# Finer-grained Q-evacuation waits in the attention score matmuls, earlier third activation load, and removal of two semaphores

A Trainium2 kernel in raw Bass, reviewed for correctness before it was run.

## The reference

~~~python
import jax, jax.numpy as jnp
from jax import lax
import numpy as np
D_MODEL = 1024
BATCH = 1
SEQ = 1024
DEPTH = 1
DEC_BATCH = 1
DEC_SEQ = 64
PAST_LEN = 512
CHUNK = 64
GMLP_CHUNK = 128
GMLP_WIDTH = 1024
GMLP_GROUPS = 8
GMLP_GROUP_DIM = GMLP_WIDTH // GMLP_GROUPS
N_HEADS = 16
N_KV_HEADS = 4
GQA_GROUP = N_HEADS // N_KV_HEADS
HEAD_DIM = 64
ATTN_WIDTH = N_HEADS * HEAD_DIM
KV_WIDTH = N_KV_HEADS * HEAD_DIM
WINDOW = 128
WIN_CHUNKS = WINDOW // CHUNK
D_FF = 2816
CONV_W = 3
EPS = 1e-6
NEG_INF = -1e30
SPLITS = [GMLP_WIDTH, 2 * GMLP_WIDTH, 2 * GMLP_WIDTH + ATTN_WIDTH,
          2 * GMLP_WIDTH + ATTN_WIDTH + KV_WIDTH, 2 * GMLP_WIDTH + ATTN_WIDTH + 2 * KV_WIDTH]
IN_COLS = 2 * GMLP_WIDTH + ATTN_WIDTH + 2 * KV_WIDTH + 2 * D_MODEL
kernel_name = 'hybrid_gmlp_swa_convffn_stream_step'
def rms_norm(x, g):
    xf = x.astype(jnp.float32)
    y = xf * lax.rsqrt(jnp.mean(xf * xf, axis=-1, keepdims=True) + EPS)
    return (y * g.astype(jnp.float32)).astype(x.dtype)
def layer_norm(x, g, b):
    xf = x.astype(jnp.float32)
    mu = jnp.mean(xf, axis=-1, keepdims=True)
    xc = xf - mu
    y = xc * lax.rsqrt(jnp.mean(xc * xc, axis=-1, keepdims=True) + EPS)
    return (y * g.astype(jnp.float32) + b.astype(jnp.float32)).astype(x.dtype)
def alibi_slopes():
    return jnp.exp2(-8.0 * jnp.arange(1, N_HEADS + 1, dtype=jnp.float32) / N_HEADS)
def gmlp_spatial(u, vn, w_s, b_s):
    B, S, _ = u.shape
    L = min(S, GMLP_CHUNK)
    nc = S // L
    idx = jnp.arange(L)
    mask = (idx[None, :] // CHUNK) <= (idx[:, None] // CHUNK)
    w = w_s[:, :L, :L] * mask[None].astype(w_s.dtype)
    vg = vn.reshape(B, nc, L, GMLP_GROUPS, GMLP_GROUP_DIM)
    s = jnp.einsum('gts,bnsgc->bntgc', w, vg) + b_s[:, :L].T[None, None, :, :, None]
    return u * s.reshape(B, S, GMLP_WIDTH)
def sink_attend(qc, kb, vb, dist, valid, sinks):
    s = jnp.einsum('bnqhgd,bnshd->bnhgqs', qc, kb).astype(jnp.float32) * (HEAD_DIM ** -0.5)
    slopes = alibi_slopes().reshape(N_KV_HEADS, GQA_GROUP, 1, 1)
    s = jnp.where(valid, s - slopes * dist.astype(jnp.float32), NEG_INF)
    sink = sinks.astype(jnp.float32).reshape(N_KV_HEADS, GQA_GROUP, 1, 1)
    m = jnp.maximum(jnp.max(s, axis=-1, keepdims=True), sink)
    e = jnp.exp(s - m)
    p = e / (jnp.sum(e, axis=-1, keepdims=True) + jnp.exp(sink - m))
    return jnp.einsum('bnhgqs,bnshd->bnqhgd', p.astype(vb.dtype), vb)
def swa_prompt(q, k, v, sinks):
    B, S = q.shape[0], q.shape[1]
    nc = S // CHUNK
    nb = WIN_CHUNKS + 1
    pad = ((0, 0), (WINDOW, 0), (0, 0), (0, 0))
    kc = jnp.pad(k, pad).reshape(B, nc + WIN_CHUNKS, CHUNK, N_KV_HEADS, HEAD_DIM)
    vc = jnp.pad(v, pad).reshape(B, nc + WIN_CHUNKS, CHUNK, N_KV_HEADS, HEAD_DIM)
    kb = jnp.concatenate([kc[:, i:i + nc] for i in range(nb)], axis=2)
    vb = jnp.concatenate([vc[:, i:i + nc] for i in range(nb)], axis=2)
    qc = q.reshape(B, nc, CHUNK, N_KV_HEADS, GQA_GROUP, HEAD_DIM)
    qi = jnp.arange(CHUNK)
    kj = jnp.arange(nb * CHUNK)
    dist = jnp.abs(qi[:, None] + WINDOW - kj[None, :])
    kpos = jnp.arange(nc)[:, None] * CHUNK - WINDOW + kj[None, :]
    valid = (kpos >= 0)[None, :, None, None, None, :]
    o = sink_attend(qc, kb, vb, dist, valid, sinks)
    return o.reshape(B, S, ATTN_WIDTH)
def swa_sample(q, k, v, cache_k, cache_v, sinks):
    B, n = q.shape[0], q.shape[1]
    w = cache_k.shape[1]
    kb = jnp.concatenate([cache_k, k], axis=1)[:, None]
    vb = jnp.concatenate([cache_v, v], axis=1)[:, None]
    qc = q.reshape(B, 1, n, N_KV_HEADS, GQA_GROUP, HEAD_DIM)
    dist = jnp.abs(jnp.arange(n)[:, None] + w - jnp.arange(w + n)[None, :])
    valid = jnp.ones((w + n,), dtype=bool)
    o = sink_attend(qc, kb, vb, dist, valid, sinks)
    return o.reshape(B, n, ATTN_WIDTH)
def conv_ffn(h, w_up, w_conv, b_conv, w_down, conv_state):
    B, S, _ = h.shape
    up = h @ w_up
    a, val = jnp.split(up, 2, axis=-1)
    hist = jnp.zeros((B, CONV_W - 1, D_FF), a.dtype) if conv_state is None else conv_state
    a_ext = jnp.concatenate([hist, a], axis=1)
    c = b_conv + sum(w_conv[i] * a_ext[:, i:i + S] for i in range(CONV_W))
    out = (jax.nn.gelu(c) * val) @ w_down
    return out, a_ext[:, -(CONV_W - 1):]
def trunk(x, params, caches):
    (ln_mix_g, w_in, ln_v_g, ln_v_b, w_s, b_s, attn_sinks, w_pa, w_pb, w_o,
     ln_ffn_g, w_up, w_conv, b_conv, w_down, ln_final_g) = params
    B, S, _ = x.shape
    new_k, new_v, new_conv, new_gv = [], [], [], []
    for l in range(DEPTH):
        h = rms_norm(x, ln_mix_g[l])
        proj = h @ w_in[l]
        u, vg, q, k, v, gates = jnp.split(proj, SPLITS, axis=-1)
        vn = layer_norm(jax.nn.gelu(vg), ln_v_g[l], ln_v_b[l])
        a_out = gmlp_spatial(jax.nn.gelu(u), vn, w_s[l], b_s[l])
        q = q.reshape(B, S, N_HEADS, HEAD_DIM)
        k = k.reshape(B, S, N_KV_HEADS, HEAD_DIM)
        v = v.reshape(B, S, N_KV_HEADS, HEAD_DIM)
        if caches is None:
            b_out = swa_prompt(q, k, v, attn_sinks[l])
            keep = min(WINDOW, S)
            new_k.append(k[:, S - keep:])
            new_v.append(v[:, S - keep:])
            conv_state = None
        else:
            b_out = swa_sample(q, k, v, caches[0][l], caches[1][l], attn_sinks[l])
            new_k.append(k)
            new_v.append(v)
            new_gv.append(vn)
            conv_state = caches[2][l]
        gate_a, gate_b = jnp.split(jax.nn.sigmoid(gates), 2, axis=-1)
        merged = gate_a * (a_out @ w_pa[l]) + gate_b * (b_out @ w_pb[l])
        x = x + merged @ w_o[l]
        f, conv_new = conv_ffn(rms_norm(x, ln_ffn_g[l]), w_up[l], w_conv[l], b_conv[l], w_down[l], conv_state)
        new_conv.append(conv_new)
        x = x + f
    y = rms_norm(x, ln_final_g)
    gv = jnp.stack(new_gv) if caches is not None else None
    return y, jnp.stack(new_k), jnp.stack(new_v), jnp.stack(new_conv), gv
def setup_inputs(seed: int = 0) -> dict:
    key = jax.random.key(seed)
    ks = jax.random.split(key, 24)
    f32 = jnp.float32
    rows = min(WINDOW, PAST_LEN)
    nrm = lambda k, shape, s: jax.random.normal(k, shape, f32) * s
    return {
        'x_prompt': nrm(ks[0], (BATCH, SEQ, D_MODEL), 1.0),
        'x_sample': nrm(ks[1], (DEC_BATCH, DEC_SEQ, D_MODEL), 1.0),
        'cache_k': nrm(ks[2], (DEPTH, DEC_BATCH, rows, N_KV_HEADS, HEAD_DIM), 1.0),
        'cache_v': nrm(ks[3], (DEPTH, DEC_BATCH, rows, N_KV_HEADS, HEAD_DIM), 1.0),
        'cache_conv': nrm(ks[4], (DEPTH, DEC_BATCH, CONV_W - 1, D_FF), 1.0),
        'ln_mix_g': 1.0 + nrm(ks[5], (DEPTH, D_MODEL), 0.02),
        'w_in': nrm(ks[6], (DEPTH, D_MODEL, IN_COLS), D_MODEL ** -0.5),
        'ln_v_g': 1.0 + nrm(ks[7], (DEPTH, GMLP_WIDTH), 0.02),
        'ln_v_b': nrm(ks[8], (DEPTH, GMLP_WIDTH), 0.02),
        'w_s': nrm(ks[9], (DEPTH, GMLP_GROUPS, GMLP_CHUNK, GMLP_CHUNK), GMLP_CHUNK ** -0.5),
        'b_s': 1.0 + nrm(ks[10], (DEPTH, GMLP_GROUPS, GMLP_CHUNK), 0.1),
        'attn_sinks': nrm(ks[11], (DEPTH, N_HEADS), 0.5),
        'w_pa': nrm(ks[12], (DEPTH, GMLP_WIDTH, D_MODEL), GMLP_WIDTH ** -0.5),
        'w_pb': nrm(ks[13], (DEPTH, ATTN_WIDTH, D_MODEL), ATTN_WIDTH ** -0.5),
        'w_o': nrm(ks[14], (DEPTH, D_MODEL, D_MODEL), D_MODEL ** -0.5),
        'ln_ffn_g': 1.0 + nrm(ks[15], (DEPTH, D_MODEL), 0.02),
        'w_up': nrm(ks[16], (DEPTH, D_MODEL, 2 * D_FF), D_MODEL ** -0.5),
        'w_conv': nrm(ks[17], (DEPTH, CONV_W, D_FF), CONV_W ** -0.5),
        'b_conv': nrm(ks[18], (DEPTH, D_FF), 0.02),
        'w_down': nrm(ks[19], (DEPTH, D_FF, D_MODEL), D_FF ** -0.5),
        'ln_final_g': 1.0 + nrm(ks[20], (D_MODEL,), 0.02),
    }
def reference(x_prompt, x_sample, cache_k, cache_v, cache_conv, ln_mix_g, w_in, ln_v_g, ln_v_b,
              w_s, b_s, attn_sinks, w_pa, w_pb, w_o, ln_ffn_g, w_up, w_conv, b_conv, w_down, ln_final_g):
    params = (ln_mix_g, w_in, ln_v_g, ln_v_b, w_s, b_s, attn_sinks, w_pa, w_pb, w_o,
              ln_ffn_g, w_up, w_conv, b_conv, w_down, ln_final_g)
    y_prompt, new_k_prompt, new_v_prompt, new_conv_prompt, _ = trunk(x_prompt, params, None)
    y_sample, new_k_sample, new_v_sample, new_conv_sample, new_gmlp_v_sample = trunk(
        x_sample, params, (cache_k, cache_v, cache_conv))
    return (y_prompt, y_sample, new_k_prompt, new_v_prompt, new_conv_prompt,
            new_k_sample, new_v_sample, new_conv_sample, new_gmlp_v_sample)
_drawn_inputs = setup_inputs
def setup_inputs(seed=0):
    import zlib
    import numpy as np
    out = dict(_drawn_inputs(seed))
    spreads = {}
    factors = {'ln_v_g': 8.113,
     'ln_v_b': 8.52,
     'attn_sinks': 4.075,
     'ln_ffn_g': 2.765,
     'b_conv': 5.543,
     'ln_final_g': 25.41,
     'cache_k': 3.927,
     'cache_v': 2.922,
     'b_s': 2.706}
    for name, (base, spread) in spreads.items():
        noise = np.random.default_rng([zlib.crc32(name.encode()), seed]).standard_normal(out[name].shape)
        drawn = base * np.exp(spread * noise) if base else spread * noise
        out[name] = __import__('jax').numpy.asarray(drawn.astype(out[name].dtype))
    for name, factor in factors.items():
        out[name] = (out[name] * factor).astype(out[name].dtype)
    return out
~~~

## The kernel before

This version passed the check below.

Parts that the change does not touch are left out, as marked.

~~~python
from contextlib import ExitStack, contextmanager
import concourse.bass as bass
from concourse import mybir
F32 = mybir.dt.float32
F32R = mybir.dt.float32r
ALU = mybir.AluOpType
ACT = mybir.ActivationFunctionType
P = 128
D = 1024
KT = D // P
SEQ, DEC = 1024, 64
T = SEQ + DEC
NT = SEQ // P + 1
CACHE = 128
HEADS, KVH, HD = 16, 4, 64
FF = 2816
FT = FF // P
EPS = 1e-6
FFN_GROUP = 8
FAR = 2.56e32
NB = 364
U0, VG0, Q0, K0, GA0, GB0 = 0, 1024, 2048, 3072, 3584, 4608
EXT = T + 4
SAMP = SEQ + 4
ATT_TILE = 48
# ... lines 26 to 37 left out
MIX = (["act", "act"], ["act", "group", "act", "group"], 3, ["group", "group"])
GATE = (["act", "act"], ["act", "act"], KT // 2 - 2, ["act", "act"])
ATT = ([], ["act", "act", "group", "group"], (2, 2), [])
FFN = (["dve"] * 4, ["dve", "dve", "group"] * 2, FT // 2 - 1,
       ["group", "group"])
class Count:
# ... lines 44 to 53 left out
    def block(self, kind):
        for _ in range(4 if kind == "group" else 1):
            self.tile(kind)
        self.add("block")
    def tile(self, kind):
        self.add(("freed", "act" if kind == "act" else "dve", self.slot("tile")))
        self.add("tile")
    @contextmanager
# ... lines 62 to 84 left out
def program(nc, x_prompt, x_sample, cache_k, cache_v, cache_conv, ln_mix_g, w_in, ln_v_g, ln_v_b, w_s, b_s,
# ... lines 86 to 88 left out
    with ExitStack() as ctx:
        def sem(name):
            return ctx.enter_context(nc.semaphore(name))
# ... lines 92 to 146 left out
        r_v = [r_a[0], r_t[1]]
        wraw = put(r_v, "wraw", [P, KT, 256])
        wide_hi = put(r_v, "wide_hi", [P, 2, KT, 256], F32R)
        wide_lo = put(r_v, "wide_lo", [P, 2, KT, 256], F32R)
        ws_raw = put(r_v, "ws_raw", [P, KT, P])
        lnv_g = put(r_v, "lnv_g", [P, D])
        lnv_b = put(r_v, "lnv_b", [P, D])
        ws_t = put(r_v, "ws_t", [P, KT, P])
        bs = put(r_v, "bs", [P, KT, P])
        tab_rows = put(r_v, "tab_rows", [P, 2, P])
        xt_b = put(r_v, "xt_b", [P, 2, D])
        r_kw = again(r_g)
        kv_raw = put(r_kw, "kv_raw", [P, KT, 256])
        k_pair = (put(r_kw, "k_hi", [P, KT, 256], F32R), put(r_kw, "k_lo", [P, KT, 256], F32R))
        r_vw = again(r_a)
        v_pair = (put(r_vw, "v_hi", [P, KT, 256], F32R), put(r_vw, "v_lo", [P, KT, 256], F32R))
        acc = put(r_a, "acc", [P, KT, T])
        grp = put(r_g, "grp", [P, 2, T])
        grp_hi = put(r_g, "grp_hi", [P, 2, T], F32R)
        grp_lo = put(r_g, "grp_lo", [P, 2, T], F32R)
        xt2 = put(again(r_g), "xt2", [P, 2, D], at=2 * T * 4)
        gate = put(r_t, "gate", [P, 2, T])
        m1 = put(again(r_t), "m1", [P, 2, T])
        r_k = again(r_s)
        k_t = put(r_k, "k_t", [P, 2, T + CACHE])
        v_tok = put(r_k, "v_tok", [P, NT + 1, 256])
        k_now = put(r_k, "k_now", [P, T + CACHE])
        v_now = put(r_k, "v_now", [P, NT + 1, P])
        bias_now = put(r_k, "bias_now", [P, 4, 256])
        dist = put(r_k, "dist", [P, 256])
        r_t2 = again(r_t)
        sc_sb = put(r_t2, "sc_sb", [P, 3, 4, 256])
        pt_sb = put(r_t2, "pt_sb", [P, 2, 4, P])
        k_tok = put(again(r_t), "k_tok", [P, 3, 256], at=2 * T * 4)
        xres = put(again(r_s), "xres", [P, KT, T])
        r_f = again(r_a)
        a_ext = put(r_f, "a_ext", [P, 2, EXT])
        conv = put(r_f, "conv", [P, 2, EXT])
        sq = put(r_f, "sq", [P, 2, T])
        r_n = again(r_t)
        rb = put(r_n, "rb", [P, T])
        ssum = put(r_n, "ssum", [P, T], at=2 * T * 4)
        r_y = again(r_t)
        fin_g = put(r_y, "fin_g", [P, D], at=T * 4)
        r_y2 = again(r_a)
        y_sb = put(r_y2, "y_sb", [P, 4, D])
        y_junk = put(r_y2, "y_junk", [P, D])
        conv_rows = put(r_y2, "conv_rows", [2 * FT, 2, P])
        pset = [ctx.enter_context(nc.psum_tensor(f"pset{i}", [P, 3, 512], F32)) for i in range(2)]
        pex = ctx.enter_context(nc.psum_tensor("pex", [P, 2, 512], F32))
        s_ident = sem("s_ident")
        s_tab_in = sem("s_tab_in")
        s_row_in = sem("s_row_in")
        s_tab_t = sem("s_tab_t")
        s_tab = sem("s_tab")
        s_ws_t = sem("s_ws_t")
        s_ws = sem("s_ws")
        s_dist = sem("s_dist")
        s_distf = sem("s_distf")
        s_x_in = [sem(f"s_x_in{i}") for i in range(4)]
        s_sq = sem("s_sq")
        s_var = sem("s_var")
        s_rstd = sem("s_rstd")
        s_xn = sem("s_xn")
        s_xnt = sem("s_xnt")
        s_h_hi = sem("s_h_hi")
        s_h = sem("s_h")
        s_wide_in = sem("s_wide_in")
        s_kv_w = sem("s_kv_w")
        s_wide_hi = sem("s_wide_hi")
        s_wide = sem("s_wide")
        s_vt = sem("s_vt")
        s_vt_free = sem("s_vt_free")
        s_ln = sem("s_ln")
        s_ln_mv = sem("s_ln_mv")
        s_ln_v = sem("s_ln_v")
        s_ln_r = sem("s_ln_r")
        s_ln_a = sem("s_ln_a")
        s_vn = sem("s_vn")
        s_mixed = sem("s_mixed")
        s_s = sem("s_s")
        s_out = sem("s_out")
        s_vnout = sem("s_vnout")
        s_load = [sem(f"s_load{i}") for i in range(2)]
        s_w_hi = sem("s_w_hi")
        s_w = sem("s_w")
        s_tile = sem("s_tile")
        s_freed = {("freed", e, s): sem(f"s_freed_{e}{s}") for e in ("act", "dve") for s in range(2)}
        s_zero = sem("s_zero")
        s_prod = sem("s_prod")
        s_grp_hi = sem("s_grp_hi")
        s_grp = sem("s_grp")
        s_m1 = sem("s_m1")
        s_spill = sem("s_spill")
        s_ktr = sem("s_ktr")
        s_kt = sem("s_kt")
        s_cache = sem("s_cache")
        s_kv_out = sem("s_kv_out")
        s_now = sem("s_now")
        s_bias = sem("s_bias")
        s_q = sem("s_q")
        s_sc = sem("s_sc")
        s_smax = sem("s_smax")
        s_neg = sem("s_neg")
        s_exp = sem("s_exp")
        s_den = sem("s_den")
        s_p = sem("s_p")
        s_ptr = sem("s_ptr")
        s_pt = sem("s_pt")
        s_o = sem("s_o")
        s_b_hi = sem("s_b_hi")
        s_b = sem("s_b")
        s_x2_in = [sem(f"s_x2_in{i}") for i in range(2)]
        s_x2t = sem("s_x2t")
        s_x2 = sem("s_x2")
        s_m1_in = [sem(f"s_m1_in{i}") for i in range(2)]
        s_gb = sem("s_gb")
        s_sq2 = sem("s_sq2")
        s_ssum = sem("s_ssum")
        s_ms = sem("s_ms")
        s_r0 = sem("s_r0")
        s_r1 = sem("s_r1")
        s_r2 = sem("s_r2")
        s_rb = sem("s_rb")
        s_h2_hi = sem("s_h2_hi")
        s_h2 = sem("s_h2")
        s_up = sem("s_up")
        s_gr = sem("s_gr")
        s_zext = sem("s_zext")
        s_hist = sem("s_hist")
        s_c0 = sem("s_c0")
        s_c1 = sem("s_c1")
        s_conv = sem("s_conv")
        s_gelu = sem("s_gelu")
        s_tail = sem("s_tail")
        s_tail_t = sem("s_tail_t")
        s_tail_r = sem("s_tail_r")
        s_yt = sem("s_yt")
        s_ysq = sem("s_ysq")
        s_yv = sem("s_yv")
        s_yr = sem("s_yr")
        s_y = sem("s_y")
        s_y_out = [sem(f"s_y_out{i}") for i in range(4)]
        s_fin_g = sem("s_fin_g")
        def k_tiles(w):
            return w[0].rearrange("(k p) c -> p k c", p=P)
        w_in_v, w_up_v = k_tiles(w_in), k_tiles(w_up)
        w_pb_v = w_pb[0].rearrange("(h r) c -> r h c", r=HD)
        def token_rows(n):
            return x_prompt[0, n * P:(n + 1) * P, :] if n < NT - 1 else x_sample[0]
        def x_slot(n):
            return (xt_a, xt_b)[n % 4 // 2][0:rows_of(n), n % 2, :]
        def v_bank(n):
            return (pex[:, 0], pex[:, 1], pset[1][:, 2])[n % 3]
        def halves(t):
            return t[:, 0:2 * NB].rearrange("p (b n) -> p b n", b=2), t[:, 2 * NB:T]
        def pieces(s):
            return pset[s][:, 0:2, 0:NB], pset[s][:, 2, 0:T - 2 * NB]
        def row128(v):
            return v.rearrange("(a n) -> a n", a=1).broadcast_to([P, v.shape[0]])
        block = ctx.enter_context(nc.Block())
        @block.sync
        def _(sp):
            def wide(w, c0):
                if w:
                    sp.wait_ge(s_wide, w)
                sp.dma_start(wraw[:], w_in_v[:, :, bass.ds(c0, 256)]).then_inc(s_wide_in, 16)
            def load_x(n):
                if n >= 4:
                    sp.wait_ge(s_xn, n - 3)
                sp.dma_start(x_slot(n), token_rows(n)).then_inc(s_x_in[n % 4], 16)
            load_x(0)
            sp.dma_start(mix_g[:], row128(ln_mix_g[0])).then_inc(s_row_in, 16)
            load_x(1)
            wide(0, VG0)
            for n in range(2, NT):
                load_x(n)
            sp.dma_start(tab_rows[0:3 * FT, 0, :], w_conv[0].rearrange("i (f p) -> (i f) p", p=P)).then_inc(s_tab_in, 16)
            sp.dma_start(tab_rows[3 * FT:5 * FT, 0, :], cache_conv[0, 0].rearrange("i (f p) -> (i f) p", p=P)).then_inc(s_tab_in, 16)
            sp.dma_start(tab_rows[0:FT, 1, :], b_conv[0].rearrange("(f p) -> f p", p=P)).then_inc(s_tab_in, 16)
            sp.dma_start(tab_rows[FT:FT + KT, 1, :], ln_ffn_g[0].rearrange("(f p) -> f p", p=P)).then_inc(s_tab_in, 16)
            sp.dma_start(ws_raw[:], w_s[0].rearrange("g t s -> t g s")).then_inc(s_tab_in, 16)
            wide(1, VG0 + 256)
            sp.dma_start(lnv_g[:], row128(ln_v_g[0])).then_inc(s_row_in, 16)
            sp.dma_start(lnv_b[:], row128(ln_v_b[0])).then_inc(s_row_in, 16)
            sp.dma_start(bs[:], b_s.rearrange("a g t -> a (g t)").broadcast_to([P, D])).then_inc(s_row_in, 16)
            sp.dma_start(sinks[:], attn_sinks.broadcast_to([P, HEADS])).then_inc(s_row_in, 16)
            for w in range(2, 4):
                wide(w, VG0 + 256 * w)
            c = Count()
            def load(srcs):
                s = c.slot()
                if c.v.get("block", 0) >= 2 or c.rate:
                    sp.wait_ge(s_w, c.get("block") - 1)
                else:
                    sp.wait_ge(s_h, NT)
                for place, src in srcs:
                    sp.dma_start(place(raw[:, s, :]), src).then_inc(s_load[s], 16)
            def part(h, k):
                return lambda slot: slot[64 * h:64 * h + 64].rearrange("p (k c) -> p k c", k=k)
            def proj(view, c0):
                load([(part(h, KT), view[64 * h:64 * h + 64, :, bass.ds(c0, P)]) for h in range(2)])
            def group(w, j, b):
                view = k_tiles(w)
                load([(part(h, 2), view[64 * h:64 * h + 64, bass.ds(2 * j, 2), 512 * b:512 * b + 512])
                      for h in range(2)])
            def load_m1(m, k):
                if not isinstance(m, int):
                    sp.wait_ge(s_prod, m + (KT - 1))
                sp.dma_start(m1[:, k, :], m1_spill[bass.ds(m, 1)].rearrange("a p t -> (a p) t"))\
                  .then_inc(s_m1_in[k], 16)
            def load_residual():
                sp.wait_ge(s_tile, c.get("tile") - 1)
                for n in range(NT):
                    if n == 2:
                        for k in range(2):
                            load_m1(k, k)
                    if n >= 2:
                        sp.wait_ge(s_x2t, n - 1)
                    sp.dma_start(xt2[0:rows_of(n), n % 2, :], token_rows(n)).then_inc(s_x2_in[n % 2], 16)
            def mix(c0, w, with_m1, early=()):
                pro, body, reps, epi = MIX
                for k in range(2):
                    proj(w_in_v, c0 + P * k)
                    if k == 1 and with_m1:
                        load_residual()
                    c.block(pro[k])
                with c.loop(sp, reps, body) as i:
                    for k in range(2):
                        if with_m1:
# ... lines 377 to 395 left out
            with c.loop(sp, ATT[2], ATT[1]) as (pair, half):
# ... lines 397 to 401 left out
                for b in range(2):
                    load([(part(h, 2), w_pb_v[:, bass.ds(pair * 8 + half * 2 + 4 * h, 2), 512 * b:512 * b + 512])
                          for h in range(2)])
                    c.block("group")
            mix(GB0, w_o, True)
            pro, body, reps, epi = FFN
            for k in range(2):
# ... lines 409 to 427 left out
            for n in range(NT):
                sp.wait_ge(s_y, n + 1)
                dst = y_prompt[0, n * P:(n + 1) * P, :] if n < NT - 1 else y_sample[0]
                sp.dma_start(dst, y_sb[0:rows_of(n), n % 4, :]).then_inc(s_y_out[n % 4], 16)
            sp.wait_ge(s_out, 32)
            for k in range(4):
# ... lines 434 to 438 left out
        def _(pool):
# ... lines 440 to 497 left out
            with pool.Fori(0, 2) as pair:
                pool.wait_ge(s_tile, pair * 20 + ATT_TILE)
                pool.tensor_copy(k_now[:], k_t[:, bass.ds(pair, 1), :].rearrange("p a c -> p (a c)")).then_inc(s_now, 1)
                pool.tensor_copy(v_now[:, 0:NT, :], v_tok[:, 0:NT, bass.ds(pair * P, P)]).then_inc(s_now, 1)
                pool.tensor_copy(v_now[0:DEC, NT, :], v_tok[0:DEC, NT, bass.ds(pair * P, P)]).then_inc(s_now, 1)
# ... lines 503 to 528 left out
        def _(act):
            copy = ACT.Copy
            act.sem_inc(s_freed["freed", "act", 0], 1)
            act.sem_inc(s_freed["freed", "act", 1], 1)
            act.sem_inc(s_vt_free, 3)
            def h_hi_part(n):
# ... lines 535 to 539 left out
                last.then_inc(s_h_hi, 1)
            def wide_hi_part(w, dst, src=wraw, arrived=s_wide_in, before=0):
                act.wait_ge(arrived, (w - before) * 16 + 16)
                act.activation(dst, src[:], copy).then_inc(s_wide_hi, 1)
            def vg(w, n):
                r = rows_of(n)
# ... lines 546 to 577 left out
            def group_hi(g):
                act.wait_ge(s_tile, c.get("tile"))
                for k in range(2):
                    act.wait_ge(s_prod, g * 2 + (k + 1))
                    act.activation(grp_hi[:, k, :], grp[:, k, :], copy).then_inc(s_grp_hi, 1)
            def evacuate(dst, func, **kw):
                act.wait_ge(s_tile, c.get("tile") + 1)
                s = c.slot("tile")
                for d, q in zip(halves(dst), pieces(s)):
                    last = act.activation(d, q, func, **kw)
                last.then_inc(s_freed["freed", "act", s], 1)
            def mix(project, between=None, after=None, early=None, first=1, pre=None):
                pro, body, reps, epi = MIX
# ... lines 591 to 639 left out
            def gate_a(k):
                act.wait_ge(s_m1, c.get("m") + 1)
                evacuate(gate[:, k, :], ACT.Sigmoid)
                c.add("m")
            mix(lambda k: evacuate(grp[:, k, :], ACT.Gelu_apprx_tanh), between=values_out, early=gate_a, first=0)
            with c.loop(act, GATE[2], GATE[1], m=2):
                for k in range(2):
# ... lines 647 to 666 left out
            act.wait_ge(s_vt_free, 6 * NT + 3)
            for dst, src in ((new_k_prompt, k_tok[:, (NT - 2) % 2, :]), (new_k_sample, k_tok[0:DEC, (NT - 1) % 2, :]),
                             (new_v_prompt, v_tok[:, NT - 2, :]), (new_v_sample, v_tok[0:DEC, NT, :])):
                act.dma_start(dst[0, 0].rearrange("t h d -> t (h d)"), src).then_inc(s_kv_out, 16)
            with c.loop(act, ATT[2], ATT[1], att=NT):
                for k in range(2):
                    split_hi()
                    evacuate(grp[:, k, :], copy, scale=HD ** -0.5)
                    c.block("act")
                for step in range(NT + 3):
                    if step >= 3:
                        n, r, q0 = step - 3, rows_of(step - 3), queries_of(step - 3)[1]
                        act.wait_ge(s_o, c.get("att") + n + 1)
                        act.activation(grp_hi[:, :, n * P:n * P + r],
                                       pset[n % 2][:, 2, 0:256].rearrange("p (k q) -> p k q", k=2)[:, :, q0:P],
                                       copy).then_inc(s_b_hi, 1)
                    if 2 <= step <= NT + 1:
# ... lines 684 to 709 left out
            def finished(b):
                for q in range(4):
                    kt, key = 4 * b + q, ("freed", "dve", q % 2)
                    act.wait_ge(s_freed[key], c.get(key) + q // 2 + 2)
                    act.activation(h2_hi[:, kt, :], xres[:, kt, :], copy,
                                   scale=ffn_c[:, FT + kt:FT + kt + 1]).then_inc(s_h2_hi, 1)
                    if kt >= 3:
                        act.wait_ge(s_ssum, kt - 2)
                    act.activation(ssum[:] if kt == 0 else sq[:, kt % 2, :], xres[:, kt, :],
                                   ACT.Square).then_inc(s_sq2, 1)
            mix(lambda k: evacuate(grp[:, k, :], ACT.Sigmoid), after=finished, pre=residual)
            def up_gate(k, first):
                f = c.get("f")
# ... lines 723 to 739 left out
            for k in range(2):
                split_hi()
                up_gate(k, True)
                c.block("dve")
                split_hi()
# ... lines 745 to 775 left out
        def _(dve):
            for key, n in ((s_freed["freed", "dve", 0], 1), (s_freed["freed", "dve", 1], 1), (s_m1, 2)):
                dve.sem_inc(key, n)
            def h_lo_part(n):
# ... lines 780 to 786 left out
            dve.wait_ge(s_row_in, 16)
            def wide_lo_part(w, dst, hi, src=wraw):
                dve.wait_ge(s_wide_hi, w + 1)
                dve.tensor_tensor(dst, src[:], hi.bitcast(F32), ALU.subtract).then_inc(s_wide, 1)
            for n in range(NT):
                r = rows_of(n)
# ... lines 793 to 814 left out
            def group_lo(g):
                for k in range(2):
                    dve.wait_ge(s_grp_hi, g * 2 + (k + 1))
                    dve.tensor_tensor(grp_lo[:, k, :], grp[:, k, :], grp_hi[:, k, :].bitcast(F32),
                                      ALU.subtract).then_inc(s_grp, 1)
            def add_group(dst, b, after=None, split=True):
                for q in range(4):
# ... lines 822 to 824 left out
                    s = c.slot("tile")
                    for d, v in zip(halves(dst[:, 4 * b + q, :]), pieces(s)):
                        last = dve.tensor_tensor(d, v, d, ALU.add)
                    last.then_inc(s_freed["freed", "dve", s], 1)
                    c.tile("group")
                    if after:
                        after(4 * b + q)
                c.add("block")
            def evacuated(k):
                key = ("freed", "act", c.slot("tile"))
                dve.wait_ge(s_freed[key], c.get(key) + 2)
            def mix(project, dst, between=None, early=None, first=1, after=None):
                pro, body, reps, epi = MIX
                for k in range(2):
# ... lines 839 to 846 left out
                with c.loop(dve, reps, body, g=1, kt=2):
                    for k in range(2):
# ... lines 849 to 853 left out
                        c.add("kt")
                        add_group(dst, k)
                    c.add("g")
                if early:
                    split_lo()
                group_lo(c.get("g"))
                if early:
                    for k in range(2):
                        early(k)
                        c.block("act")
                        if k == 0:
                            split_lo()
                add_group(dst, 0, after)
                c.add("g")
                add_group(dst, 1, after)
            def values():
                dve.wait_ge(s_row_in, 16 * 5)
# ... lines 871 to 904 left out
            def product(k, kt):
                at = kt * P
                p = grp[:, k, 0:SEQ].rearrange("p (n t) -> p n t", t=P)
                dve.tensor_tensor(p, p, gs[:, 0:NT - 1, bass.ds(at, P)], ALU.mult)
                p = grp[:, k, SEQ:T]
                dve.tensor_tensor(p, p, gs[:, NT - 1, bass.ds(at, DEC)], ALU.mult).then_inc(s_prod, 1)
            def project_u(k):
# ... lines 912 to 917 left out
            def gate_early(k):
                key = ("freed", "act", c.slot("tile"))
                gate_in.append((s_freed[key], c.get(key) + 2))
            mix(project_u, acc, between=mixed, early=gate_early, first=0)
            def gated(m, k):
# ... lines 923 to 958 left out
            with c.loop(dve, ATT[2], ATT[1], att=NT, den=2 * NT) as (pair, half):
# ... lines 960 to 968 left out
                for step in range(NT + 4):
# ... lines 970 to 999 left out
                    if step >= 4:
                        n, r, q0 = step - 4, rows_of(step - 4), queries_of(step - 4)[1]
                        dve.wait_ge(s_b_hi, c.get("att") + n + 1)
                        at = (slice(None), slice(None), slice(n * P, n * P + r))
                        dve.tensor_tensor(grp_lo[at], pset[n % 2][:, 2, 0:256].rearrange("p (k q) -> p k q", k=2)[:, :, q0:P],
                                          grp_hi[at].bitcast(F32), ALU.subtract).then_inc(s_b, 1)
                c.add("att", NT)
# ... lines 1007 to 1009 left out
            def merge(k):
                evacuated(k)
                a = acc[:, bass.ds(c.get("kt"), 1), :].rearrange("p a t -> p (a t)")
                dve.tensor_tensor(grp[:, k, :], grp[:, k, :], a, ALU.mult).then_inc(s_gb, 1)
                dve.wait_ge(s_gb, c.get("kt") + 1)
                dve.wait_ge(s_m1_in[k], c.get("kt", 2) * 16 + 16)
                dve.tensor_tensor(grp[:, k, :], grp[:, k, :], m1[:, k, :], ALU.add).then_inc(s_prod, 1)
            def h2_lo_part(kt):
                dve.wait_ge(s_h2_hi, kt + 1)
# ... lines 1019 to 1037 left out
            def up_gate(k, first=False):
# ... lines 1039 to 1043 left out
                for d, v, m in ext_pieces(a_ext[:, k], s):
                    last = dve.tensor_tensor(d, v, m, ALU.mult)
                last.then_inc(s_freed["freed", "dve", s], 1)
                dve.tensor_copy(spare[:, 2:3], half_neg[:]).then_inc(s_up, 1)
                dve.wait_ge(s_c0, f + 1)
# ... lines 1049 to 1052 left out
            def up_value(k):
# ... lines 1054 to 1060 left out
                dve.wait_ge(s_tile, c.get("tile") + 1)
                g = grp[:, k, :]
                dve.tensor_tensor(halves(g)[0], p0, d0, ALU.mult)
                dve.tensor_tensor(g[:, 2 * NB:SEQ], p1, d1, ALU.mult)
                dve.tensor_tensor(g[:, SEQ:T], p2, d2, ALU.mult).then_inc(s_freed["freed", "dve", s], 1)
                dve.tensor_copy(spare[:, 3:4], half_neg[:]).then_inc(s_prod, 1)
            dve.wait_ge(s_zext, 1)
            pro, body, reps, epi = FFN
            for k in range(2):
                split_lo()
                if k == 0:
                    norm_factor()
                up_gate(k, True)
                c.block("dve")
                split_lo()
# ... lines 1076 to 1104 left out
        def _(pe):
            def products(out, lhs, rhs, first=True, last=True):
                for n, (a, b) in enumerate(((0, 0), (0, 1), (1, 0))):
                    mm = pe.matmul(out, lhs[a], rhs[b], start=first and n == 0, stop=last and n == 2)
# ... lines 1109 to 1143 left out
            TB = [(b, b * NB, min(T, b * NB + NB)) for b in range(3)]
            PASSES = ((0, 0), (0, 1), (1, 0))
            w_pair = (w_hi, w_lo)
            def set_free():
                s = c.slot("tile")
                for e in ("act", "dve"):
                    key = ("freed", e, s)
                    pe.wait_ge(s_freed[key], c.get(key) + 1)
                return s
            def project(kind, x_pair, ready=None, after=None):
# ... lines 1154 to 1168 left out
            ALL = [(k, n) for k in range(2) for n in range(3)]
            def group_tile(ws, q, s, ks_passes, first=True, last=True, blks=(0, 1, 2)):
                for i, (k, n) in enumerate(ks_passes):
                    a, b = PASSES[n]
# ... lines 1173 to 1178 left out
            def group(g=None, att=None, begun=0):
# ... lines 1180 to 1183 left out
                for q in range(4):
# ... lines 1185 to 1195 left out
                    c.tile("group")
# ... lines 1197 to 1211 left out
                    project("act", (h_hi, h_lo))
                for b in range(2):
                    group(c.get("g"))
                c.add("g")
            def spatial():
                pe.wait_ge(s_ws, 1)
                for n in range(NT):
                    r, dst = rows_of(n), (pex, *pset)[n % 3]
                    if n in (1, 2):
                        key = ("freed", "act", n - 1)
                        pe.wait_ge(s_freed[key], c.get(key) + 1)
                    pe.wait_ge(s_vn, n + 1)
                    if n >= 3:
                        pe.wait_ge(s_s, n - 2)
                    for g in range(KT):
                        last = pe.matmul(dst[:, g // 4, g % 4 * P:g % 4 * P + r], gs[0:r, n, g * P:g * P + P],
                                         ws_t[0:r, g, 0:r], start=True, stop=True)
                    last.then_inc(s_mixed, 1)
                pe.wait_ge(s_s, NT - 1)
            mix(between=spatial, early=2)
            with c.loop(pe, GATE[2], GATE[1]):
                for k in range(2):
                    project("act", (h_hi, h_lo))
            for k in range(2):
                project("act", (h_hi, h_lo))
            key = ("freed", "act", 0)
            pe.wait_ge(s_freed[key], c.get(key) + 1)
            def transpose_k(n):
                r = rows_of(n) if n < NT else CACHE
                if n < NT:
                    pe.wait_ge(s_vt_free, 4 * NT + n + 1 + 3)
                else:
                    pe.wait_ge(s_cache, 32)
                if n >= 2:
                    pe.wait_ge(s_kt, n - 1)
                for p in range(2):
                    last = pe.transpose(pex[:, n % 2, p * P:p * P + r],
                                        k_tok[0:r, n % 2 if n < NT else 2, p * P:p * P + P], ident[0:r, 0:r])
                last.then_inc(s_ktr, 1)
            pe.wait_ge(s_wide, 5)
            for n in range(NT):
                wide_tile(4, n, [v[:] for v in k_pair], pset[0][:, n % 3])
                if n:
                    transpose_k(n - 1)
            pe.wait_ge(s_wide, 6)
            for n in range(NT):
                wide_tile(5, n, [v[:] for v in v_pair], pset[0][:, n % 3])
                if n < 2:
                    transpose_k(NT - 1 + n)
            pe.wait_ge(s_vt_free, 6 * NT + 3)
            pe.wait_ge(s_kt, NT + 1)
            with c.loop(pe, ATT[2], ATT[1], att=NT) as (pair, half):
                for k in range(2):
                    project("act", (h_hi, h_lo))
                for s in range(2):
                    key = ("freed", "act", s)
                    pe.wait_ge(s_freed[key], c.get(key) + 1)
                pe.wait_ge(s_now, pair * 3 + 3)
                for step in range(NT + 3):
                    if step == NT:
                        pe.wait_ge(s_w, c.get("block") + 1)
                        pe.wait_ge(s_smax, c.get("att") + NT)
                        pe.wait_ge(s_b, c.get("att") + 3)
                        for q in range(2):
                            group_tile(c.slot(), q, q, ALL, blks=(0,))
                    if step > NT:
                        pe.wait_ge(s_b, c.get("att") + 6)
                        group_tile(c.slot(), step - NT - 1, step - NT - 1, ALL, blks=(1,))
                    if step < NT:
                        n, q0 = step, queries_of(step)[0]
                        k0, w, _ = keys_of(n)
                        dst = pset[n % 2]
                        if n >= 2:
                            pe.wait_ge(s_smax, c.get("att") + (n - 1))
                        for e in range(4):
                            h, k = e // 2, e % 2
                            last = pe.matmul(dst[:, h, 256 * k:256 * k + w],
                                             grp[64 * h:64 * h + 64, k, q0:q0 + P],
                                             k_now[64 * h:64 * h + 64, k0:k0 + w], start=True, stop=True)
                        last.then_inc(s_sc, 1)
                    if step >= 3:
                        n = step - 3
                        pe.wait_ge(s_pt, c.get("att") + n + 1)
                        if n >= 2:
                            pe.wait_ge(s_b, c.get("att") + (n - 1))
                        tiles = key_tiles(n)
                        for h in range(2):
                            for j, (slot, rows) in enumerate(tiles):
                                last = pe.matmul(
                                    pset[n % 2][64 * h:64 * h + 64, 2, 0:256].rearrange("p (k q) -> p k q", k=2)[:, :, :],
                                    v_now[0:rows, slot, 64 * h:64 * h + 64],
                                    pt_sb[0:rows, j, 2 * h:2 * h + 2, :],
                                    start=j == 0, stop=j == len(tiles) - 1)
                        last.then_inc(s_o, 1)
                    if 2 <= step <= NT + 1:
                        n = step - 2
                        pe.wait_ge(s_p, c.get("att") + n + 1)
                        for j, (_, rows) in enumerate(key_tiles(n)):
                            for e in range(4):
                                last = pe.transpose(pex[0:rows, j, e * P:e * P + P],
                                                    sc_sb[:, n % 3, e, j * P:j * P + rows], ident[:])
                        last.then_inc(s_ptr, 1)
                c.add("att", NT)
                for b in range(2):
                    group(att=c.get("att"), begun=2 if b == 0 else 0)
            def residual(k, kt):
                n = kt - 3 if k == 0 else kt + 5
                if not (0 <= n < 5 if k == 0 else n < NT):
                    return
                r = rows_of(n)
                pe.wait_ge(s_x2_in[n % 2], 16 * (n // 2 + 1))
                if n >= 1:
                    pe.wait_ge(s_x2, n)
                for q in range(KT):
                    last = pe.transpose(pex[:, q // 4, q % 4 * P:q % 4 * P + r],
                                        xt2[0:r, n % 2, q * P:q * P + P], ident[0:r, 0:r])
                last.then_inc(s_x2t, 1)
            mix(after=residual)
            def mean_squares(kt):
                if kt == KT - 3:
                    pe.wait_ge(s_ssum, KT - 1)
                    for n in range(NT):
                        last = pe.matmul(pex[0:rows_of(n), 0, n:n + 1], ssum[:, n * P:n * P + rows_of(n)], mean_col[:],
                                         start=True, stop=True)
                    last.then_inc(s_ms, 1)
                if kt == KT - 2:
                    key = ("freed", "dve", 1)
                    pe.wait_ge(s_freed[key], c.get(key) + 1)
                    pe.wait_ge(s_r1, 1)
                    for n in range(NT):
                        r = rows_of(n)
                        last = pe.matmul(pset[1][:, n // 4, n % 4 * P:n % 4 * P + r],
                                         stat[0:r, 2, n:n + 1].broadcast_to([r, P]), ident[0:r, 0:r], start=True, stop=True)
                    last.then_inc(s_r2, 1)
            pro, body, reps, epi = FFN
# ... lines 1347 to 1366 left out
            pe.wait_ge(s_tail_r, 2)
            key = ("freed", "dve", 0)
            pe.wait_ge(s_freed[key], c.get(key) + 1)
            for n in range(NT):
                r = rows_of(n)
                if n >= 3:
                    pe.wait_ge(s_y, n - 2)
                for kt in range(KT):
                    if n == 0 and kt == KT - 1:
                        key = ("freed", "dve", 1)
                        pe.wait_ge(s_freed[key], c.get(key) + 1)
                    last = pe.transpose((pex, *pset)[n % 3][0:r, kt // 4, kt % 4 * P:kt % 4 * P + P],
                                        xres[:, kt, n * P:n * P + r], ident[:])
                last.then_inc(s_yt, 1)
_INS = ["x_prompt", "x_sample", "cache_k", "cache_v", "cache_conv", "ln_mix_g", "w_in", "ln_v_g", "ln_v_b", "w_s",
        "b_s", "attn_sinks", "w_pa", "w_pb", "w_o", "ln_ffn_g", "w_up", "w_conv", "b_conv", "w_down", "ln_final_g"]
_OUTS = [(1, SEQ, D), (1, DEC, D), (1, 1, 128, KVH, HD), (1, 1, 128, KVH, HD), (1, 1, 2, FF),
         (1, 1, DEC, KVH, HD), (1, 1, DEC, KVH, HD), (1, 1, 2, FF), (1, 1, DEC, D)]
def kernel(**inputs):
# ... lines 1386 to 1391 left out
    for name in _INS:
        a = _np.ascontiguousarray(inputs[name])
        arrays[f"in_{name}_dram"] = a
        args.append(nc.dram_tensor(f"in_{name}_dram", a.shape, _mybir.dt.from_np(a.dtype), kind="ExternalInput").ap())
    for i, shape in enumerate(_OUTS):
        args.append(nc.dram_tensor(f"out_{i}_dram", shape, _mybir.dt.float32, kind="ExternalOutput").ap())
    args.append(nc.dram_tensor("m1_spill", (KT, P, T), _mybir.dt.float32, kind="Internal").ap())
# ... lines 1399 to 1402 left out
~~~

## The change

The tensor engine should start the first score matmuls of each attention trip as soon as the first of the two Q tiles has been evacuated, instead of waiting for both. The score loop is reordered so that both heads reading `grp[:, 0, :]` come first and those reading `grp[:, 1, :]` follow, each pair behind its own evacuation wait. The third row tile of x is loaded before the first wide weight block so that the opening normalisation is fed sooner. Two semaphores regarded as no longer needed, `s_tab` and `s_q`, are dropped.

~~~diff
--- before.py
+++ after.py
@@ -197,9 +197,8 @@
         s_ident = sem("s_ident")
         s_tab_in = sem("s_tab_in")
         s_row_in = sem("s_row_in")
         s_tab_t = sem("s_tab_t")
-        s_tab = sem("s_tab")
         s_ws_t = sem("s_ws_t")
         s_ws = sem("s_ws")
         s_dist = sem("s_dist")
         s_distf = sem("s_distf")
@@ -243,9 +242,8 @@
         s_cache = sem("s_cache")
         s_kv_out = sem("s_kv_out")
         s_now = sem("s_now")
         s_bias = sem("s_bias")
-        s_q = sem("s_q")
         s_sc = sem("s_sc")
         s_smax = sem("s_smax")
         s_neg = sem("s_neg")
         s_exp = sem("s_exp")
@@ -317,10 +315,11 @@
                 sp.dma_start(x_slot(n), token_rows(n)).then_inc(s_x_in[n % 4], 16)
             load_x(0)
             sp.dma_start(mix_g[:], row128(ln_mix_g[0])).then_inc(s_row_in, 16)
             load_x(1)
+            load_x(2)
             wide(0, VG0)
-            for n in range(2, NT):
+            for n in range(3, NT):
                 load_x(n)
             sp.dma_start(tab_rows[0:3 * FT, 0, :], w_conv[0].rearrange("i (f p) -> (i f) p", p=P)).then_inc(s_tab_in, 16)
             sp.dma_start(tab_rows[3 * FT:5 * FT, 0, :], cache_conv[0, 0].rearrange("i (f p) -> (i f) p", p=P)).then_inc(s_tab_in, 16)
             sp.dma_start(tab_rows[0:FT, 1, :], b_conv[0].rearrange("(f p) -> f p", p=P)).then_inc(s_tab_in, 16)
@@ -1262,11 +1261,8 @@
             pe.wait_ge(s_kt, NT + 1)
             with c.loop(pe, ATT[2], ATT[1], att=NT) as (pair, half):
                 for k in range(2):
                     project("act", (h_hi, h_lo))
-                for s in range(2):
-                    key = ("freed", "act", s)
-                    pe.wait_ge(s_freed[key], c.get(key) + 1)
                 pe.wait_ge(s_now, pair * 3 + 3)
                 for step in range(NT + 3):
                     if step == NT:
                         pe.wait_ge(s_w, c.get("block") + 1)
@@ -1282,13 +1278,16 @@
                         k0, w, _ = keys_of(n)
                         dst = pset[n % 2]
                         if n >= 2:
                             pe.wait_ge(s_smax, c.get("att") + (n - 1))
-                        for e in range(4):
-                            h, k = e // 2, e % 2
-                            last = pe.matmul(dst[:, h, 256 * k:256 * k + w],
-                                             grp[64 * h:64 * h + 64, k, q0:q0 + P],
-                                             k_now[64 * h:64 * h + 64, k0:k0 + w], start=True, stop=True)
+                        for k in range(2):
+                            if n == 0:
+                                key = ("freed", "act", k)
+                                pe.wait_ge(s_freed[key], c.get(key) + 1)
+                            for h in range(2):
+                                last = pe.matmul(dst[:, h, 256 * k:256 * k + w],
+                                                 grp[64 * h:64 * h + 64, k, q0:q0 + P],
+                                                 k_now[64 * h:64 * h + 64, k0:k0 + w], start=True, stop=True)
                         last.then_inc(s_sc, 1)
                     if step >= 3:
                         n = step - 3
                         pe.wait_ge(s_pt, c.get("att") + n + 1)
~~~

## The check

The check is the build for the chip, then a run in the instruction-level simulator with its race detector on. The run must end, and the outputs must be finite and agree with the reference within bounds. The ways it can end:

A. it passes
B. a data race: two accesses to the same memory (SBUF, PSUM or DRAM) that nothing orders, a PSUM bank conflict among them
C. a semaphore race: a wait that different increments can meet, or an increment or clear that is not ordered with a wait and can change what the wait sees
D. deadlock or hang: instructions wait on each other for ever, whether the build finds the cycle, the simulator stops, or the run times out
E. NaN or inf turns up in an output or on the way
F. wrong values: finite, but they differ from the reference by more than the check allows
G. a read of memory that was never written or still holds another tile's data, or an access out of bounds
H. the build refuses the kernel: no space, an operand or instruction that the hardware rules do not allow, or a check of the builder such as low-precision accumulation
I. the chip stops the program with an error

## The review, before the run

**Score matmuls at step 0 (most exposed).** The old code waited on `("freed", "act", 0)` and `("freed", "act", 1)` before any score. The new code waits on slot `k` just before the two matmuls that read `grp[..., k, ...]`. This needs Q tile `k` to sit in slot `k`.

- Tiles before attention: the first mix has 2 + 3·10 + 8 = 40, and the gate section has 2 + 2·2 + 2 = 8. The total is 48, which matches `ATT_TILE = 48`.
- 48 is even, and each trip adds 2 + 8 = 10 tiles. So in all four trips k=0 lands in slot 0 and k=1 in slot 1.
- If the parity were swapped, the first wait would name the later ACT evacuation. That is still safe, because ACT runs in order.

**Counts.** Before attention, 8 act tiles have used each slot. After the two projections `c.get(key)` is 9, so the wait is for 10. The initial `act.sem_inc(..., 1)` plus 9 evacuations gives 10. Later trips need 11, 12 and 13. Nothing calls `c.tile` between the projections and step 0, so the moved waits keep their old values. Only ACT increments these semaphores, and its next increment needs a later PE tile, so no other increment can satisfy the wait.

**k=0 matmuls while ACT still evacuates k=1.**
- PE reads `grp[:, 0, q0:q0+P]` while ACT writes `grp[:, 1, :]`, so the bytes are disjoint.
- PE writes `pset[0]` banks 0 and 1 while ACT reads `pset[1]`. The Trainium skill's PSUM page makes a collision a matter of the same bank and quadrant, and these banks differ.
- `pset[0]` is free: ACT's last read of it is what slot 0's increment marks. DVE's older reads were covered by `set_free()` before the projection.

**Step 1 and later.** Step 1 writes `pset[1]` with no wait of its own. PE has already passed the slot 1 wait inside step 0 in the same in-order stream. From `n >= 2` the `s_smax` wait is unchanged. The pre-started `group_tile` calls and the `pex` transposes also come after step 0.

**Reordering h and k.** Each score matmul is its own `start=True, stop=True` group into a distinct region. A later `start` in the same bank clears written-bits, not data, and the old order did the same. The alternating row halves write different banks (`dst[:, h]`), so two row tiles never share a bank. `last` is now k=1, h=1, which is again the final matmul. The Trainium skill's TensorE page says matmuls complete in program order, so `s_sc` still covers all four and still rises once per step.

**Python names.** `k`, `h` and `key` are rebound, but later code in the step sets its own `h` and does not read the others. `k0`, `w` and `dst` are intact.

**Deadlock.** ACT evacuates k=0, then splits and evacuates k=1. Both need only `s_tile` and weight loads issued independently of the scores. `s_now` is waited on as before.

**Load order.** `load_x(2)` has no wait (n < 4) and increments its own `s_x_in[2]`. It fills `xt_b[:, 0, :]`, placed apart from `wraw` in the same region. The loop now starts at 3, so each tile is loaded exactly once. Tile 6 reuses that slot behind `s_xn >= 3`, as before. The order of `s_row_in` increments is unchanged.

**Removed semaphores.** Neither `s_tab` nor `s_q` appears in any shown line besides its definition. A use in an omitted line would be a NameError at build. This deserves the least trust, since it cannot be closed from the shown text. `s_tab_t` and `s_tab_in` are separate names and remain. The Q path is ordered by `s_freed`, which leaves `s_q` no visible job.

**Numerics, shapes and dtypes.** Operands and scales are unchanged.

Chances: A 93%, B 2%, C 1%, D 1%, E 0.5%, F 0.5%, G 0.5%, H 1%, I 0.5%.

Forecast: A

## The result

The version passed the check.

## Which parts matter

Each of these was run through the same check:

- the change without its part at lines 201 to 201 (from `s_tab = sem("s_tab")`) of the kernel before: passed the check
- the change without its part at lines 247 to 247 (from `s_q = sem("s_q")`) of the kernel before: passed the check
- the change without its part at lines 1286 to 1290 (from `for e in range(4):`) of the kernel before: failed with a data race ("RaceCondition: Single-core race (core 0) / READ(grp_91) without proper synchronization with prior op WRITE(grp_91) which is Activation instruction #163, but this READ is only synchronized with Activation instructions through #162. / Prior Instruction I-1307 : ACT Activation wait:S[s_tile]>=R[Activation_tmp_1304] out=[dt.float32@grp_91_set:[[2176, 128], [1, 728]]] in=[dt.float32@pset0_set:[[1536, 128], [512, 2], [1, 364]], 0, 0.125, 0] func=ActivationFunctionType.Copy ")

## Why

The version passed. The main edit is a moved wait, and the run without the loop hunk shows that its two halves belong together.

**Q tiles in `grp`.** ACT writes `grp[:, k, :]` in `evacuate`. PE reads it at step 0 through `grp[64 * h:64 * h + 64, k, q0:q0 + P]`. Nothing orders the two except `pe.wait_ge(s_freed[key], c.get(key) + 1)`, now placed before each k.

With the old `for e in range(4):` loop put back and the up-front waits still gone, the check reported a data race. The read of `grp` was ordered only "through #162", while ACT instruction #163 wrote `grp`. The printed write takes 728 columns from `pset0` with scale 0.125. That is the first piece of a Q evacuation: two blocks of `NB = 364`, and `HD ** -0.5`. So neither `pe.wait_ge(s_now, pair * 3 + 3)` nor any earlier wait on PE covers this read.

**Which slot holds which Q tile.** The new code ties k to slot k.
- The first mix uses 2 + 3·10 + 8 = 40 tiles and the gate section 8, so attention starts at tile 48, an even number.
- Each trip uses 2 + 8 = 10 tiles, so k=0 takes slot 0 in all four trips. The `pset0` source in the race message agrees.
- For these two waits, swapped parity would cost overlap, not correctness: the first wait would then be met by the later ACT evacuation, and ACT runs in order.

**Counts.** Each slot has 8 act tiles before attention, and 9 after the first trip's two projections. PE waits for 10. The initial `act.sem_inc` plus nine evacuations makes 10, and later trips need 11, 12 and 13. The increment sits on the last of an evacuation's two activations, so it covers both pieces.

**PSUM.** While ACT still reads `pset[1]` for k=1, the k=0 scores write banks 0 and 1 of `pset[0]`. ACT has finished with `pset[0]` once slot 0's count is met. Step 1 writes `pset[1]` after PE has passed the slot 1 wait in its own stream. Had the second wait been left out, the k=1 reads would have nothing to order them (not run).

**Order of heads.** Each score matmul is a complete `start=True, stop=True` group in its own columns, so the new k-then-h order leaves the values unchanged. `last` is still the fourth matmul, and `s_sc` still rises once per step.

**Load order.** `load_x(2)` has n < 4, so it takes no wait. It fills `xt_b[:, 0, :]` and increments `s_x_in[2]`. The loop then starts at 3, so each tile is loaded once. Leaving the loop at `range(2, NT)` would have loaded tile 2 twice and shifted the counts of `s_x_in[2]` (not run).

**Removed semaphores.** The whole kernel builds and runs without `s_tab` and `s_q`, so nothing that was executed names them. Keeping either one also passes, so both removals are clean-up.

**Not settled.** No run isolates the load reordering, and none removes just one of the two new waits. No timing is shown, so the gain from the finer waits is unknown.

## On a chip

By the new order, consecutive score matmuls alternate between partitions 0–63 and 64–127, which are different row groups and could overlap on the array. The code sends them to different banks (`dst[:, h]`), and the Trainium skill's TensorE page says matmuls complete in program order, so `s_sc` on the last one should still cover all four. No chip run is shown, so this and any speed-up remain open.

## The review in hindsight

The forecast was right. The deciding step was the wait count: 10, met by one initial increment plus nine evacuations. The tile count, 48 before attention and 10 per trip, puts k in slot k, which by the review's own argument matters, for these two waits, for the overlap rather than for correctness. The race message from the run without the loop hunk names `pset0` as the source of the Q write, which fits that mapping.

The review also saw that step 1 writes `pset[1]` "with no wait of its own" and closed it by PE's in-order stream.

It gave least trust to the removal of `s_tab` and `s_q`, because uses in omitted lines could not be excluded. The passing build closed that.

It could have said more plainly that the per-k waits are the only ordering for the step 0 reads, so that deleting the old loop without adding them would race. It argued that the new waits suffice, but not that they are indispensable.

## What to carry to other kernels

When a wait is moved closer to its consumer, treat the deletion and the new wait as one edit: here the deletion alone gave a data race on `grp`. Check that every read, and every write that reuses a buffer the old wait guarded, still has a wait ahead of it in its engine's stream, and that later instructions which relied on the old wait come after the new one. Where one wait for two buffers is split by slot, count tiles over every trip to see which buffer each slot's semaphore covers.
